# A change to a kernel

A Trainium2 kernel in raw Bass. Each change is traced through the code before it is run; then its result is given, and at the end why.

## The inputs

From the reference program:

~~~python
D_MODEL = 1024
BATCH = 1
SEQ = 128
DEPTH = 2
DEC_BATCH = 1
DEC_SEQ = 128
PAST_LEN = 128
GRID_W = 64
N_EVEN = (DEPTH + 1) // 2
N_ODD = DEPTH // 2
A_W = D_MODEL // 2
DH_A = 64
H_A = A_W // DH_A
NA_KH = 8
NA_KW = 16
QCB = 16
KCB = 32
NCB = GRID_W // QCB
B_W = D_MODEL // 2
DK = 128
DV = 128
H_B = B_W // DK
CONV_K = 3
CHUNK = 64
MIX_W = A_W + B_W
IN_COLS = 3 * A_W + 4 * B_W + 4 * H_B
POOL_WINDOWS = (2, 4, 8, 16)
POOL_G = D_MODEL // len(POOL_WINDOWS)
D_FF = 7 * D_MODEL // 2
N_EXP = 8
TOP_K = 2
EPS = 1e-6
NEG_INF = -1e30
kernel_name = 'hybrid_diffusion_prefix_step'
_drawn_inputs = setup_inputs
def setup_inputs(seed: int = 0) -> dict:
    key = jax.random.key(seed)
    keys = iter(jax.random.split(key, 40))
    def nrm(shape, scale):
        return jax.random.normal(next(keys), shape, jnp.float32) * scale
    d = D_MODEL
    dt = jnp.exp(jax.random.uniform(next(keys), (N_EVEN, 2, H_B), jnp.float32, math.log(1e-3), math.log(1e-1)))
    a_log = jnp.log(jax.random.uniform(next(keys), (N_EVEN, 2, H_B), jnp.float32, 1.0, 16.0))
    return {
        'x_prompt': nrm((BATCH, SEQ, d), 1.0),
        'x_sample': nrm((DEC_BATCH, DEC_SEQ, d), 1.0),
        'cache_k_ctx': nrm((DEC_BATCH, N_EVEN, PAST_LEN, H_A, DH_A), 1.0),
        'cache_v_ctx': nrm((DEC_BATCH, N_EVEN, PAST_LEN, H_A, DH_A), 1.0),
        'state_delta': nrm((DEC_BATCH, N_EVEN, 2, H_B, DK, DV), 0.1),
        'c': nrm((DEC_BATCH, d), 1.0),
        'c_ctx': nrm((d,), 1.0),
        'w_mod': nrm((DEPTH, d, 6 * d), 0.5 * d ** -0.5),
        'b_mod': nrm((DEPTH, 6 * d), 0.02),
        'norm_g': 1.0 + nrm((DEPTH, 2, d), 0.1),
        'final_g': 1.0 + nrm((d,), 0.1),
        'w_in': nrm((N_EVEN, d, IN_COLS), d ** -0.5),
        'conv_w': nrm((N_EVEN, CONV_K, 3 * B_W), CONV_K ** -0.5),
        'a_log': a_log,
        'dt_bias': dt + jnp.log(-jnp.expm1(-dt)),
        'rpb': nrm((N_EVEN, H_A, 2 * NA_KH - 1, 2 * NA_KW - 1), 0.1),
        'o_gain': 1.0 + nrm((N_EVEN, DV), 0.1),
        'w_out': nrm((N_EVEN, MIX_W, d), MIX_W ** -0.5),
        'ffn_gate': nrm((N_EVEN, d, D_FF), d ** -0.5),
        'ffn_up': nrm((N_EVEN, d, D_FF), d ** -0.5),
        'ffn_down': nrm((N_EVEN, D_FF, d), D_FF ** -0.5),
        'pool_w': nrm((N_ODD, len(POOL_WINDOWS), POOL_G, POOL_G), POOL_G ** -0.5),
        'pool_scale': 1.0 + nrm((N_ODD, d), 0.1),
        'w_router': nrm((N_ODD, d, N_EXP), d ** -0.5),
        'moe_gate': nrm((N_ODD, N_EXP, d, D_FF), d ** -0.5),
        'moe_up': nrm((N_ODD, N_EXP, d, D_FF), d ** -0.5),
        'moe_down': nrm((N_ODD, N_EXP, D_FF, d), D_FF ** -0.5),
    }
def setup_inputs(seed=0):
    import zlib
    import numpy as np
    out = dict(_drawn_inputs(seed))
    spreads = {}
    factors = {'rpb': 32.299, 'o_gain': 3.639, 'cache_k_ctx': 3.035}
    for name, (base, spread) in spreads.items():
        noise = np.random.default_rng([zlib.crc32(name.encode()), seed]).standard_normal(out[name].shape)
        drawn = base * np.exp(spread * noise) if base else spread * noise
        out[name] = __import__('jax').numpy.asarray(drawn.astype(out[name].dtype))
    for name, factor in factors.items():
        out[name] = (out[name] * factor).astype(out[name].dtype)
    return out
~~~

## The kernel

This version passes the check below. Parts that the changes do not touch are left out, as marked.

~~~python
from contextlib import ExitStack
import concourse.bass as bass
from concourse import mybir
F32 = mybir.dt.float32
R32 = mybir.dt.float32r
I32 = mybir.dt.int32
U32 = mybir.dt.uint32
BF16 = mybir.dt.bfloat16
ALU = mybir.AluOpType
ACT = mybir.ActivationFunctionType
AX = mybir.AxisListType
P = 128
D = 1024
KT = D // P
NB = 2
H_A, DH_A, A_W = 8, 64, 512
H_B, DK, B_W = 4, 128, 512
GRID_W = 64
# ... lines 19 to 21 left out
D_FF = 3584
NC = D_FF // 512
N_EXP = 8
# ... lines 25 to 28 left out
RAW = 6
# ... lines 30 to 32 left out
WIN = MOD0 + 24
MOD1 = WIN + 14
WOUT = MOD1 + 24
FFN = WOUT + 4
MOE = FFN + 6 * NC
# ... lines 38 to 58 stand in the diff
    return ap.unsqueeze(axis).broadcast_to(shape)
def build(nc, x_prompt, x_sample, cache_k, cache_v, state0, c, c_ctx, w_mod, b_mod, norm_g, final_g,
          w_in, conv_w, a_log, dt_bias, rpb, o_gain, w_out, ffn_gate, ffn_up, ffn_down, pool_w,
          pool_scale, w_router, moe_gate, moe_up, moe_down,
          y_prompt, y_sample, new_k, new_v, new_state):
    top = ExitStack()
    with top:
        def sbuf(stack, name, shape, dt=F32):
            return stack.enter_context(nc.sbuf_tensor(name, [P, *shape], dt))
        s = {n: top.enter_context(nc.semaphore(n)) for n in SEMS}
        raw_full = [top.enter_context(nc.semaphore(f"raw_full{i}")) for i in range(RAW)]
        ps = top.enter_context(nc.psum_tensor("ps", [P, 8, 512], F32))
# ... lines 71 to 78 left out
        rowsA = sbuf(top, "rowsA", [P])
        rowsB = sbuf(top, "rowsB", [P])
# ... lines 81 to 97 left out
        R = sbuf(mixer, "R", [16, P])
# ... lines 99 to 129 left out
        tail = ExitStack()
# ... lines 131 to 134 left out
        hTf1 = sbuf(tail, "hTf1", [KT, 256])
        hTh1 = sbuf(tail, "hTh1", [KT, 256], R32)
        hTl1 = sbuf(tail, "hTl1", [KT, 256], R32)
        sg = sbuf(tail, "sg", [NB, 512])
        hc = sbuf(tail, "hc", [NB, 512])
        hcTh = sbuf(tail, "hcTh", [4, 256], R32)
        hcTl = sbuf(tail, "hcTl", [4, 256], R32)
        zr = sbuf(tail, "zr", [640], R32)
        band = sbuf(tail, "band", [4, P])
        pooling = ExitStack()
        poolw = sbuf(pooling, "poolw", [KT, POOL_G])
# ... lines 146 to 153 stand in the diff
        Sm = sbuf(tail, "Sm", [NB, P], R32)
        iota = sbuf(tail, "iota", [P])
        sup = sbuf(tail, "sup", [P])
        w_rt = sbuf(tail, "w_rt", [KT, N_EXP])
        rt = sbuf(tail, "rt", [16, NB, N_EXP])
        idx8 = sbuf(tail, "idx8", [NB, 8], U32)
        posj = sbuf(tail, "posj", [NB * N_EXP + 1, NB])
        gatej = sbuf(tail, "gatej", [NB * N_EXP + 1, NB])
        gcur = sbuf(tail, "gcur", [NB])
        npass = sbuf(tail, "npass", [1], I32)
        tail.close()
        acc = xn1
# ... lines 166 to 169 left out
        def load(sp, n, k, src, first=False):
            if not first:
                sp.wait_ge(s["lo_ready"], n - RAW + 1)
            sp.dma_start(raw[:, k % RAW], src).then_inc(raw_full[k % RAW], 16)
        def split_hi(act, n, k, turn):
            act.wait_ge(raw_full[k % RAW], 16 * turn)
            act.wait_ge(s["weights_used"], n + 1)
            nc.scalar.activation(w_hi[:, k % SPLIT], raw[:, k % RAW], ACT.Copy).then_inc(s["hi_ready"], 1)
        def split_lo(dve, n, k):
            dve.wait_ge(s["hi_ready"], n + 1)
            nc.vector.tensor_tensor(w_lo[:, k % SPLIT], raw[:, k % RAW], w_hi[:, k % SPLIT].bitcast(F32),
                                    ALU.subtract).then_inc(s["lo_ready"], 1)
        def used(n):
            return n + 1 + SPLIT
        def rows(w, kt0, c0):
            return w.rearrange("(t p) n -> p t n", p=P)[:, kt0:kt0 + 4, bass.ds(c0, 512)]
        def multiply(pe, n, k, xh, xl, kt0, banks, start, stop):
            pe.wait_ge(s["lo_ready"], n + 1)
            for i, (b, bank) in enumerate(banks):
                cut = slice(b * P, b * P + P)
                for t in range(4):
                    st = start and t == 0
                    en = stop and t == 3
                    nc.tensor.matmul(ps[:, bank, :], xh[:, kt0 + t, cut], w_hi[:, k % SPLIT, t, :], start=st, stop=False)
                    nc.tensor.matmul(ps[:, bank, :], xl[:, kt0 + t, cut], w_hi[:, k % SPLIT, t, :], start=False, stop=False)
                    last = nc.tensor.matmul(ps[:, bank, :], xh[:, kt0 + t, cut], w_lo[:, k % SPLIT, t, :],
                                            start=False, stop=en)
            last.then_inc(s["weights_used"], 1)
        @block.sync
        def _(sp):
            def mod_load(l, base, i0):
                def body(i, first=False):
                    for k in range(6):
                        load(sp, base + 6 * i + k, base + k, rows(w_mod[l], 4 * (k % 2), (3 * i + k // 2) * 512), first)
                if i0:
# ... lines 205 to 210 stand in the diff
                    n = WIN + 2 * i + h
                    load(sp, n, n, rows(w_in[0], 4 * h, ch * 512))
            mod_load(1, MOD1, 0)
            for n in range(WOUT, FFN):
                load(sp, n, n, rows(w_out[0], 4 * ((n - WOUT) % 2), (n - WOUT) // 2 * 512))
            def swiglu(n0, gate, up, down):
                for k in range(4):
                    load(sp, n0 + k, k, rows(gate if k < 2 else up, 4 * (k % 2), 0))
                with sp.Fori(1, NC) as cc:
                    m = n0 + 6 * cc - 2
                    for k in range(6):
                        src = (rows(gate if k < 2 else up, 4 * (k % 2), cc * 512) if k < 4 else
                               down.rearrange("(c t p) n -> c p t n", p=P, t=4)[
                                   cc - 1, :, :, (k - 4) * 512:(k - 3) * 512])
                        load(sp, m + k, 4 + k, src)
                for k in range(2):
                    load(sp, n0 + UNITS_E - 2 + k, 4 + k,
                         down.rearrange("(c t p) n -> c p t n", p=P, t=4)[NC - 1, :, :, k * 512:(k + 1) * 512])
# ... lines 229 to 231 left out
            sp.wait_ge(s["npass_ready"], 1)
            passes = nc.sync.value_load(npass[0:1, 0:1], min_val=1, max_val=2)
# ... lines 234 to 242 left out
        def _(pool):
# ... lines 244 to 261 left out
            pool.sem_inc(s["tri_ready"], 1)
# ... lines 263 to 286 left out
            nc.gpsimd.tensor_copy(attn[:, :, :], rep(sm[:, 8], 2, P)).then_inc(s["grep_ready"], 1)
# ... lines 288 to 325 left out
            pool.wait_ge(s["state_stored"], 48)
            nc.gpsimd.memset(zr[:, :].bitcast(F32), 0.0).then_inc(s["zr_ready"], 1)
            def gates(i):
                pool.wait_ge(s["gcol_ready"], i // 2 + 1)
# ... lines 330 to 344 left out
            step(nc.gpsimd.memset(posj[:, :, :], -1.0))
            step(nc.gpsimd.memset(gatej[:, :, :], 0.0))
            nc.gpsimd.iota(iota[:, :], pattern=[[1, P]], base=0, channel_multiplier=0,
                           allow_small_or_imprecise_dtypes=True).then_inc(s["band_ready"], 1)
# ... lines 349 to 354 stand in the diff
            steps = [0]
            def step(ins):
                steps[0] += 1
                ins.then_inc(s["act_step"], 1)
# ... lines 359 to 370 stand in the diff
            fetch(alog[:, :], a_log[0].rearrange("d h -> (d h)").partition_broadcast(P), "small_loaded")
            fetch(dtb[:, :], dt_bias[0].rearrange("d h -> (d h)").partition_broadcast(P), "small_loaded")
            fetch(ogain[:, :], o_gain[0].partition_broadcast(P), "small_loaded")
            fetch(s0[:, :, :, :], state0[0, 0].rearrange("d h k v -> k d h v"), "cache_loaded")
            fetch(kc[:, :], cache_k[0, 0].rearrange("t h d -> t (h d)"), "cache_loaded")
            fetch(vc[:, :], cache_v[0, 0].rearrange("t h d -> t (h d)"), "cache_loaded")
            nh, nr, nd = rpb.shape[1:]
            for qr in range(NROW):
                for kr in range(NROW):
                    src = bass.AP(tensor=rpb.tensor, offset=(nr // 2 + kr - qr) * nd + nd // 2 - (GRID_W - 1),
                                  ap=[[1, GRID_W], [nr * nd, nh], [1, GRID_W]])
                    fetch(bias[qr * GRID_W:(qr + 1) * GRID_W, :, kr * GRID_W:(kr + 1) * GRID_W], src, "bias_loaded")
            act.wait_ge(s["rows_turned"], 1)
            nc.scalar.activation(csil[:, :], ps[:, 7, 0:16], ACT.Silu).then_inc(s["csil_ready"], 1)
            def mod_split(base, l):
                with act.Fori(0, 4) as i:
                    def copy_row(j):
                        act.wait_ge(s["weights_used"], used(base + 6 * i + 2 * j + 1))
                        nc.scalar.activation(m4[0:4, j], ps[0:4, j, :], ACT.Copy).then_inc(s["mod_rows_copied"], 1)
# ... lines 390 to 396 left out
            def norm(i):
                xn = xn0 if i == 0 else xn1
                if i == 0:
                    act.wait_ge(s["x_loaded"], 32)
                else:
                    act.wait_ge(s["x_updated"], i)
                for b in range(NB):
                    nc.scalar.activation(xn[:, b], x[:, b], ACT.Square, accum_out=sumsq[:, b:b + 1])\
# ... lines 405 to 411 stand in the diff
                        last = nc.scalar.activation(hTf[:, t, b * P:b * P + P], ps[:, 4 + 2 * b + t // 4, (t % 4) * P:(t % 4 + 1) * P],
# ... lines 413 to 418 stand in the diff
                        .then_inc(s["h_hi_ready"], 1)
            mod_split(MOD0, 0)
            norm(0)
            act.wait_ge(s["scp_ready"], 1)
            modulate(0, 0, hTf0, hTh0)
            def copy_proj(i):
                kind, _ = WIN_ORDER[i]
                act.wait_ge(s["weights_used"], used(WIN + 2 * i + 1))
                b0 = 4 * (i % 2)
# ... lines 428 to 432 left out
                src = ps[:, b0:b0 + 2, :] if kind in ("av", "z") else ps[:, b0:b0 + 4, 0:256]
                nc.scalar.activation(out, src, ACT.Copy, scale=scale).then_inc(s["proj_saved"], 1)
# ... lines 435 to 528 left out
            def swiglu(n0, turn0, hbase, nb):
                def save_hidden(cnt):
                    for b in range(nb):
                        act.wait_ge(s["h_turned"], cnt + b + 1)
                        nc.scalar.activation(hcTh[:, :, b * P:b * P + P],
                                             ps[:, 2 * b if nb == 2 else 4, :].rearrange("p (t n) -> p t n", n=P), ACT.Copy)\
                            .then_inc(s["hc_hi"], 1)
                def gate_silu(n_gate):
                    act.wait_ge(s["weights_used"], used(n_gate))
                    for b in range(nb):
                        nc.scalar.activation(sg[:, b], ps[:, 2 * b, :], ACT.Silu).then_inc(s["silu_ready"], 1)
                for k in range(4):
                    split_hi(act, n0 + k, k, turn0 + 1)
                gate_silu(n0 + 1)
                with act.Fori(1, NC) as cc:
                    m = n0 + 6 * cc - 2
                    for k in range(6):
                        if k == 2:
                            save_hidden(hbase + nb * (cc - 1))
                        split_hi(act, m + k, 4 + k, turn0 + cc + (4 + k) // RAW)
                        if k == 3:
                            gate_silu(m + 1)
                split_hi(act, n0 + UNITS_E - 2, 4, turn0 + NC)
                save_hidden(hbase + nb * (NC - 1))
                split_hi(act, n0 + UNITS_E - 1, 5, turn0 + NC)
            swiglu(FFN, FFN // RAW, 0, NB)
            norm(2)
            fetch(poolw[:, :, :], pool_w[0].rearrange("g (t p) n -> p (g t) n", p=P), "poolw_loaded")
# ... lines 557 to 563 stand in the diff
                act.wait_ge(s["htok_turned"], b + 1)
# ... lines 565 to 584 stand in the diff
            steps = [0]
            VT = nc.vector.tensor_tensor
            def step(ins):
                steps[0] += 1
                ins.then_inc(s["dve_step"], 1)
                dve.wait_ge(s["dve_step"], steps[0])
            dve.wait_ge(s["rows_turned"], 2)
# ... lines 592 to 599 left out
            VT(csp[:, :, 2:4], cs, csp[:, :, 0:2].bitcast(F32), ALU.subtract).then_inc(s["csplit_ready"], 1)
            def mod_rest(base, l):
                with dve.Fori(0, 4) as i:
                    for k in range(6):
                        split_lo(dve, base + 6 * i + k, base + k)
                    dve.wait_ge(s["mod_cols_turned"], 4 * l + i + 1)
                    VT(mcol[:, l, bass.ds(12 * i, 12), :], ps[:, 3, 0:24].rearrange("p (k b) -> p k b", b=NB),
                       rep(bcol[:, l, bass.ds(12 * i, 12)], 2, NB), ALU.add).then_inc(s["mod_cols_saved"], 1)
                dve.wait_ge(s["mod_cols_saved"], 4 * l + 5)
# ... lines 609 to 617 left out
                dve.sem_inc(s["scp_ready"], 1)
                dve.sem_inc(s["gcol_ready"], 1)
            def norm(i, normalise=True):
                xn = xn0 if i == 0 else xn1
                dve.wait_ge(s["sumsq_ready"], 2 * i + 2)
                nc.vector.tensor_scalar(var[:, :], sumsq[:, :], 1.0 / D, EPS, ALU.mult, ALU.add).then_inc(s["var_ready"], 1)
                dve.wait_ge(s["std_ready"], i + 1)
                step(nc.vector.reciprocal(rstd[:, :], std[:, :]))
# ... lines 626 to 632 stand in the diff
                        last = nc.vector.tensor_scalar(hTf[:, t, b * P:b * P + P], ps[:, 4 + 2 * b, t * P:t * P + P],
# ... lines 634 to 640 stand in the diff
            dve.sem_inc(s["mod_cols_saved"], 1)
            mod_rest(MOD0, 0)
            norm(0)
            modulate(0, 0, hTf0, hTh0, hTl0)
            dve.wait_ge(s["ab_turned"], 1)
            nc.vector.tensor_copy(ab.rearrange("p b n -> p (b n)"), ps[:, 7, 0:32]).then_inc(s["ab_saved"], 1)
# ... lines 647 to 651 left out
            dve.wait_ge(s["small_loaded"], 64)
            step(VT(col(0).rearrange("p (b n) -> p b n", b=NB), ab[:, :, 0:8], rep(dtb[:, :], 1, NB), ALU.add))
            nc.vector.tensor_scalar(col(2), col(0), 0.0, None, ALU.max)
            nc.vector.scalar_tensor_tensor(col(1), col(0), -1.0, col(0), ALU.mult, ALU.max).then_inc(s["soft_in"], 1)
            dve.wait_ge(s["softplus_l"], 1)
            dve.wait_ge(s["soft_in"], 1)
            nc.vector.tensor_scalar(col(9), col(6), 0.5, 0.5, ALU.mult, ALU.add).then_inc(s["beta_ready"], 1)
# ... lines 659 to 663 left out
            for tap in (0, 2):
                for t in range(12):
# ... lines 666 to 669 left out
                    src = b_ch[:, t].rearrange("p (b n) -> p b n", b=NB)
                    dst, src = ((conv_tmp(t)[:, :, 1:P], src[:, :, 0:P - 1]) if tap == 0 else
# ... lines 672 to 716 left out
            nc.vector.scalar_tensor_tensor(qv, qv, DK ** -0.5, LT[:, 0:8], ALU.mult, ALU.mult).then_inc(s["qn_ready"], 1)
# ... lines 718 to 771 left out
            nc.vector.tensor_scalar(sm[:, 15, 0:8], sm[:, 14, 0:8], 1.0 / DK, EPS, ALU.mult, ALU.add).then_inc(s["yss_ready"], 1)
# ... lines 773 to 796 left out
                dve.sem_inc(s["x_updated"], 1)
# ... lines 798 to 800 left out
            def swiglu(n0, hbase, nb):
                def save_hidden(cnt):
                    for b in range(nb):
                        dve.wait_ge(s["hc_hi"], cnt + b + 1)
                        VT(hcTl[:, :, b * P:b * P + P], ps[:, 2 * b if nb == 2 else 4, :].rearrange("p (t n) -> p t n", n=P),
                           hcTh[:, :, b * P:b * P + P].bitcast(F32), ALU.subtract).then_inc(s["hc_lo"], 1)
                def hidden(n_up, cnt):
                    dve.wait_ge(s["weights_used"], used(n_up))
                    for b in range(nb):
                        dve.wait_ge(s["silu_ready"], cnt + b + 1)
                        VT(hc[:, b], sg[:, b], ps[:, 2 * b + 1, :], ALU.mult).then_inc(s["h_ready"], 1)
                for k in range(4):
                    split_lo(dve, n0 + k, k)
                hidden(n0 + 3, hbase)
                with dve.Fori(1, NC) as cc:
                    m = n0 + 6 * cc - 2
                    for k in range(6):
                        if k == 2:
                            save_hidden(hbase + nb * (cc - 1))
                        split_lo(dve, m + k, 4 + k)
                    hidden(m + 3, hbase + nb * cc)
                split_lo(dve, n0 + UNITS_E - 2, 4)
                save_hidden(hbase + nb * (NC - 1))
                split_lo(dve, n0 + UNITS_E - 1, 5)
# ... lines 825 to 829 left out
            VT(band[:, :, :], band[:, :, :], rep(ident[:, :], 1, 4), ALU.subtract).then_inc(s["band_scaled"], 1)
            norm(2)
            for b in range(NB):
                dve.wait_ge(s["pooled"], b + 1)
                VT(hTf1[:, :, b * P:b * P + P], ps[:, 2 * b:2 * b + 2, :].rearrange("p a (c n) -> p (a c) n", n=P),
                   rep(scp[:, 2, :, b], 2, P), ALU.mult).then_inc(s["yp_ready"], 1)
# ... lines 836 to 842 stand in the diff
                last = nc.vector.max(rt[:, 1, b], rt[:, 0, b])
            step(last)
            for b in range(NB):
                last = nc.vector.max_index(idx8[:, b], rt[:, 1, b], rt[:, 0, b])
            step(last)
            VT(rt[:, 5, :, 0:1], rt[:, 1, :, 1:2], rt[:, 1, :, 0:1], ALU.subtract).then_inc(s["route_dd"], 1)
# ... lines 849 to 853 left out
            dve.sem_inc(s["mask_ready"], 1)
            dve.wait_ge(s["route_exp"], 1)
# ... lines 856 to 862 left out
            dve.wait_ge(s["pos_turned"], 1)
# ... lines 864 to 870 left out
            nc.vector.tensor_scalar(npass[:, :], rt[:, 12, 0, 0:1], float(P), 1.0, ALU.is_gt, ALU.add).then_inc(s["npass_ready"], 1)
            for b in range(NB):
                dve.wait_ge(s["htok_hi"], b + 1)
                VT(htok_l[:, b], ps[:, 4 + 2 * b:6 + 2 * b, :].rearrange("p a n -> p (a n)"), htok_h[:, b].bitcast(F32),
                   ALU.subtract).then_inc(s["htok_lo"], 1)
# ... lines 876 to 907 stand in the diff
                step(VT(x[:, b], x[:, b], acc[:, b], ALU.add))
            dve.sem_inc(s["x_updated"], 1)
            norm(4, normalise=False)
            dve.wait_ge(s["finalg_loaded"], 16)
            for b in range(NB):
                last = nc.vector.scalar_tensor_tensor(xn1[:, b], x[:, b], rstd[:, b:b + 1], finalg, ALU.mult, ALU.mult)
            last.then_inc(s["y_ready"], 1)
        @block.tensor
        def _(pe):
            MM = nc.tensor.matmul
            def turn(out, src, n=P):
                return nc.tensor.transpose(out, src, ident[0:n, 0:n])
            pe.sem_inc(s["weights_used"], SPLIT)
            pe.wait_ge(s["consts_ready"], 1)
            pe.wait_ge(s["rows_loaded"], 96)
            turn(ps[:, 7, 0:92], rowsA[0:92, :], 92).then_inc(s["rows_turned"], 1)
            turn(ps[:, 6, 128:224], rowsB[0:96, :], 96).then_inc(s["rows_turned"], 1)
# ... lines 925 to 958 left out
            for i, (kind, _) in enumerate(WIN_ORDER):
                b0 = 4 * (i % 2)
# ... lines 961 to 1122 left out
            for n in range(WOUT, FFN):
                h, cc = (n - WOUT) % 2, (n - WOUT) // 2
# ... lines 1125 to 1136 left out
            def swiglu(n0, hbase, nb, xh, xl, before_last=None):
                down = [(b, (4 + 2 * b) if nb == 2 else 2) for b in range(nb)]
                def gate_up(m, start_k):
                    for k in range(4):
                        banks = [(b, 2 * b + k // 2) for b in range(nb)]
                        multiply(pe, m + k, start_k + k, xh, xl, 4 * (k % 2), banks, k % 2 == 0, k % 2 == 1)
                def down_proj(m, start_k, stop=False):
                    for k in range(2):
                        multiply(pe, m + k, start_k + k, hcTh, hcTl, 0, [(b, bk + k) for b, bk in down], False, stop)
                def turn_hidden(cnt):
                    for b in range(nb):
                        pe.wait_ge(s["h_ready"], cnt + b + 1)
                        for t in range(4):
                            last = turn(ps[:, 2 * b if nb == 2 else 4, t * P:t * P + P], hc[:, b, t * P:t * P + P])
                        last.then_inc(s["h_turned"], 1)
                for _, bk in down:
                    for k in range(2):
                        MM(ps[:, bk + k, :], zr[:, 0:P], zr[:, P:P + 512], start=True, stop=False)
                gate_up(n0, 0)
                turn_hidden(hbase)
                with pe.Fori(1, NC) as cc:
                    m = n0 + 6 * cc - 2
                    if nb == 2:
                        pe.wait_ge(s["hc_lo"], hbase + nb * cc)
                    gate_up(m, 4)
                    pe.wait_ge(s["hc_lo"], hbase + nb * cc)
                    down_proj(m + 4, 8)
                    turn_hidden(hbase + nb * cc)
                if before_last is not None:
                    before_last()
                pe.wait_ge(s["hc_lo"], hbase + nb * NC)
                down_proj(n0 + UNITS_E - 2, 4, stop=True)
            swiglu(FFN, 0, NB, hTh1, hTl1)
            pe.wait_ge(s["band_ready"], 1)
            MM(ps[:, 3, :], ones[:, :], flat(band), start=True, stop=True).then_inc(s["counts_turned"], 1)
            pe.wait_ge(s["band_scaled"], 1)
            for b in range(NB):
                pe.wait_ge(s["xn_ready"], 4 + b + 1)
# ... lines 1175 to 1177 left out
                last.then_inc(s["pooled"], 1)
            pe.wait_ge(s["poolw_loaded"], 16)
            for b in range(NB):
                pe.wait_ge(s["yp_ready"], b + 1)
                for g in range(4):
                    for t in range(2):
                        last = MM(ps[:, 4 + 2 * b + g // 2, (g % 2) * 256:(g % 2 + 1) * 256], hTf1[:, 2 * g + t, b * P:b * P + P],
                                  poolw[:, 2 * g + t, :], start=t == 0, stop=t == 1)
            last.then_inc(s["pool_mixed"], 1)
# ... lines 1187 to 1193 stand in the diff
                for t in range(KT):
                    last = MM(ps[:, 0, 8 * b:8 * b + 8], hTf1[:, t, b * P:b * P + P], w_rt[:, t, :], start=t == 0, stop=t == KT - 1)
            last.then_inc(s["logits_turned"], 1)
            for b in range(NB):
                for t in range(KT):
                    last = turn(ps[:, 4 + 2 * b + t // 4, (t % 4) * P:(t % 4 + 1) * P], hTf1[:, t, b * P:b * P + P])
                last.then_inc(s["htok_turned"], 1)
            pe.wait_ge(s["mask_ready"], 1)
            MM(ps[:, 1, 0:8], sup[:, :], rt[:, 7, 0], start=True, stop=True)
            MM(ps[:, 1, 8:16], ones[:, :], rt[:, 7, 0], start=True, stop=False)
# ... lines 1204 to 1238 stand in the diff
_OUTS = [(1, 128, 1024), (1, 128, 1024), (1, 1, 128, 8, 64), (1, 1, 128, 8, 64), (1, 1, 2, 4, 128, 128)]
def kernel(**inputs):
    import numpy as _np
    import concourse.bacc as _bacc
# ... lines 1243 to 1255 left out
~~~

## The check

Each version is built for the chip and then run in the instruction-level simulator with its race detector on. The run must end, and the outputs must be finite and agree with the reference within bounds. A version can fail by a data race, a semaphore race, a deadlock, NaN or inf, wrong values, a read of memory that it has not written, or a refusal by the build. The simulator fills memory that was never written with NaN and refuses most reads of bytes that still belong to an earlier tile. The race detector takes semaphore waits and drains, with what follows from them, as order. Queue order serves between TensorE's matmuls and transposes, except in the row-tile case below; on another engine it does not order a compute instruction's write after an earlier compute instruction's read, whatever the distance. It also counts as data races, when nothing orders them, two engines on one PSUM bank and 32-partition quadrant, reads included; two matmuls from different row tiles of one tiling mode into one bank and quadrant; and two Pool instructions in which different Q7 cores both read or both write the same 16 partitions, the cores being counted from each operand's start partition. A wait on an engine's compute instruction covers its earlier compute instructions. Most reads of SBUF or PSUM bytes last written under another tensor's name are refused, padding included.

## Change 1, to the kernel above

~~~diff
--- before.py
+++ after.py
@@ -38,21 +38,21 @@
 UNITS_E = 6 * NC
 assert FFN % RAW == 0 and MOE % RAW == 0 and UNITS_E % RAW == 0
 WIN_ORDER = (("b", 3), ("b", 4), ("b", 5), ("aq", 0), ("ak", 1), ("av", 2), ("z", 6))
-SEMS = """tri_ready LT_saved L_beta L_masked L_turned ab_saved ab_turned acc_added acc_zeroed act_step attnT_saved
+SEMS = """LT_saved L_beta L_masked L_turned ab_saved ab_turned acc_added acc_zeroed act_step attnT_saved
 attn_masked attn_turned band_ready band_scaled beta_ready bias_loaded bias_masked cache_loaded
 cols_saved consts_ready conv_done conv_mid conv_sum counts_turned csil_ready csplit_ready ct_ready
 decay_ready diag_ready diff_ready dve_step egc_ready finalg_loaded g_ready gates_saved gates_turned
-gathered gc_saved gc_turned gcol_ready gcrow_turned grep_ready hT_by_scalar hT_by_vector h_hi_ready
-h_lo_ready h_ready h_turned hc_hi hc_lo hi_ready htok_hi htok_lo htok_turned k_saved k_turned
-kd_ready kdf_ready kn_ready ks_turned ktok_saved ktok_turned lo_ready logits_turned m1_saved
-m1_turned mask_ready mod_cols_saved mod_cols_turned mod_rows_copied mx_ready npass_ready o_b_turned
-o_turned oa_ready ob0_ready pT_saved p_exp p_in p_turned pool_mixed pool_step pooled poolw_loaded
-pos_turned proj_saved qn_ready qs_turned rhs_ready route_dd route_exp rows_loaded rows_turned
-rq_ready s_saved scattered scores_turned scp_ready silu_ready silu_z small_loaded soft_in
-softplus_l sq_ready ss_turned st_ready state_saved state_stored state_turned std_ready sumsq_ready
-v_turned var_ready vnew_saved vnew_turned weights_used x1_tmp x_loaded x_updated xg_hi xg_lo
-xn_ready xn_turned xx_saved xx_turned yT_hi yT_lo y_hi y_lo y_ready y_stored y_turned yb_ready
-yp_ready yss_ready ystd_ready z_gained zr_ready""".split()
+gathered_hi gathered_lo gc_saved gc_turned gcol_ready gcrow_turned grep_ready hT_by_scalar
+hT_by_vector h_hi_ready h_lo_ready h_ready h_turned hc_hi hc_lo hi_ready htok_hi htok_lo
+htok_turned k_saved k_turned kd_ready kdf_ready kn_ready ks_turned ktok_saved ktok_turned lo_ready
+logits_turned m1_saved m1_turned mask_ready mod_cols_saved mod_cols_turned mod_rows_copied mx_ready
+npass_ready o_b_turned o_turned oa_ready ob0_ready pT_saved p_exp p_in p_turned pool_mixed
+pool_step pooled poolw_loaded pos_turned proj_saved qn_ready qs_turned result_zeroed rhs_ready
+route_dd route_exp rows_loaded rows_turned rq_ready s_saved scattered scores_turned scp_ready
+silu_ready silu_z small_loaded soft_in softplus_l sq_ready ss_turned st_ready state_saved
+state_stored state_turned std_ready sumsq_ready tri_ready v_turned var_ready vnew_saved vnew_turned
+weights_used x1_tmp x_loaded x_updated xg_hi xg_lo xn_ready xn_turned xx_saved xx_turned yT_hi
+yT_lo y_hi y_lo y_ready y_stored y_turned yb_ready yp_ready yss_ready ystd_ready z_gained zr_ready""".split()
 def rep(ap, axis, n):
     shape = list(ap.shape)
     shape.insert(axis, n)
@@ -146,8 +146,6 @@
         pooling.close()
         htok_h = sbuf(tail, "htok_h", [NB, D], R32)
         htok_l = sbuf(tail, "htok_l", [NB, D], R32)
-        xgTh = sbuf(tail, "xgTh", [KT, P], R32)
-        xgTl = sbuf(tail, "xgTl", [KT, P], R32)
         yh = sbuf(tail, "yh", [D], R32)
         yl = sbuf(tail, "yl", [D], R32)
         ST = sbuf(tail, "ST", [NB, P], R32)
@@ -205,6 +203,13 @@
                     body(0, first=True)
                 with sp.Fori(i0, 4) as i:
                     body(i)
+            for part, src in ((rowsA[0:8, :], c_ctx.rearrange("(k p) -> k p", p=P)),
+                              (rowsA[8:16, :], c[0].rearrange("(k p) -> k p", p=P)),
+                              (rowsA[16:48, :], norm_g.rearrange("l w (k p) -> (l w k) p", p=P)),
+                              (rowsA[48:84, :], conv_w[0].rearrange("i (t p) -> (i t) p", p=P)),
+                              (rowsA[84:92, :], pool_scale[0].rearrange("(k p) -> k p", p=P)),
+                              (rowsB[0:96, :], b_mod.rearrange("l (k p) -> (l k) p", p=P))):
+                sp.dma_start(part, src).then_inc(s["rows_loaded"], 16)
             mod_load(0, MOD0, 1)
             for i, (_, ch) in enumerate(WIN_ORDER):
                 for h in range(2):
@@ -349,6 +354,8 @@
             gates(2)
             gates(3)
             pool.wait_ge(s["xn_turned"], 6)
+            nc.gpsimd.memset(Sm[:, :, :].bitcast(F32), 0.0)
+            nc.gpsimd.memset(gcur[:, :], 0.0)
             nc.gpsimd.memset(acc[:, :, :], 0.0).then_inc(s["acc_zeroed"], 1)
         @block.scalar
         def _(act):
@@ -359,12 +366,7 @@
                 act.wait_ge(s["act_step"], steps[0])
             def fetch(dst, src, name):
                 act.dma_start(dst, src).then_inc(s[name], 16)
-            fetch(rowsA[0:8, :], c_ctx.rearrange("(k p) -> k p", p=P), "rows_loaded")
-            fetch(rowsA[8:16, :], c[0].rearrange("(k p) -> k p", p=P), "rows_loaded")
-            fetch(rowsA[16:48, :], norm_g.rearrange("l w (k p) -> (l w k) p", p=P), "rows_loaded")
-            fetch(rowsA[48:84, :], conv_w[0].rearrange("i (t p) -> (i t) p", p=P), "rows_loaded")
-            fetch(rowsA[84:92, :], pool_scale[0].rearrange("(k p) -> k p", p=P), "rows_loaded")
-            fetch(rowsB[0:96, :], b_mod.rearrange("l (k p) -> (l k) p", p=P), "rows_loaded")
+            act.wait_ge(s["rows_loaded"], 96)
             fetch(x[:, 0], x_prompt[0], "x_loaded")
             fetch(x[:, 1], x_sample[0], "x_loaded")
             fetch(w_ab[:, :, :], w_in[0].rearrange("(t p) n -> p t n", p=P)[:, :, 7 * 512:7 * 512 + 16], "small_loaded")
@@ -405,7 +407,7 @@
                         .then_inc(s["sumsq_ready"], 1)
                 act.wait_ge(s["var_ready"], i + 1)
                 nc.scalar.activation(std[:, :], var[:, :], ACT.Sqrt).then_inc(s["std_ready"], 1)
-            def modulate(m, i, hTf, hTh):
+            def modulate(m, i, hTf, hTh=None):
                 for b in range(NB):
                     act.wait_ge(s["xn_turned"], 2 * m + b + 1)
                     for t in range(4, KT):
@@ -413,6 +415,8 @@
                                                     ACT.Identity, scale=scp[:, i, t, b:b + 1],
                                                     bias=mcol[:, i // 2, 24 * (i % 2) + t, b:b + 1])
                     last.then_inc(s["hT_by_scalar"], 1)
+                    if hTh is None:
+                        continue
                     act.wait_ge(s["hT_by_scalar"], 2 * m + b + 1)
                     act.wait_ge(s["hT_by_vector"], 2 * m + b + 1)
                     nc.scalar.activation(hTh[:, :, b * P:b * P + P], hTf[:, :, b * P:b * P + P], ACT.Copy)\
@@ -557,7 +561,7 @@
             save_gate(2)
             norm(3)
             fetch(w_rt[:, :, :], w_router[0].rearrange("(t p) e -> p t e", p=P), "poolw_loaded")
-            modulate(2, 3, hTf1, hTh1)
+            modulate(2, 3, hTf1)
             save_gate(3)
             fetch(finalg, final_g.partition_broadcast(P), "finalg_loaded")
             for b in range(NB):
@@ -565,20 +569,53 @@
                 nc.scalar.activation(htok_h[:, b], ps[:, 4 + 2 * b:6 + 2 * b, :], ACT.Copy).then_inc(s["htok_hi"], 1)
             act.wait_ge(s["route_dd"], 1)
             nc.scalar.activation(rt[:, 5, :, 1:2], rt[:, 5, :, 0:1], ACT.Exp).then_inc(s["route_exp"], 1)
-            def save_gathered(cnt):
-                act.wait_ge(s["gathered"], cnt)
-                nc.scalar.activation(xgTh.rearrange("p (a c) n -> p a (c n)", c=4), ps[:, 6:8, :], ACT.Copy)\
-                    .then_inc(s["xg_hi"], 1)
+            def save_gathered(q, cnt):
+                act.wait_ge(s["gathered_hi"], cnt)
+                nc.scalar.activation(hTh1[:, :, q * P:q * P + P].rearrange("p (a c) n -> p a c n", c=4),
+                                     ps[:, 6:8, :].rearrange("p a (c n) -> p a c n", n=P), ACT.Copy).then_inc(s["xg_hi"], 1)
+            def save_result(n_last):
+                act.wait_ge(s["weights_used"], used(n_last))
+                nc.scalar.activation(yh.rearrange("p (a n) -> p a n", n=512), ps[:, 2:4, :], ACT.Copy).then_inc(s["y_hi"], 1)
+            def expert(n0, turn0, hbase, q, j):
+                def save_hidden(cnt):
+                    act.wait_ge(s["h_turned"], cnt + 1)
+                    nc.scalar.activation(hcTh[:, :, 0:P], ps[:, 4, :].rearrange("p (t n) -> p t n", n=P), ACT.Copy)\
+                        .then_inc(s["hc_hi"], 1)
+                def gate_silu(n_gate):
+                    act.wait_ge(s["weights_used"], used(n_gate))
+                    nc.scalar.activation(sg[:, 0], ps[:, 0, :], ACT.Silu).then_inc(s["silu_ready"], 1)
+                def chunk(cc, peeled):
+                    m = n0 + 6 * cc - 2
+                    for k in range(6):
+                        if k == 2:
+                            save_hidden(hbase + cc - 1)
+                            if peeled == 2:
+                                save_gathered(1 - q, j + 2)
+                        split_hi(act, m + k, 4 + k, turn0 + cc + (4 + k) // RAW)
+                        if k == 3:
+                            gate_silu(m + 1)
+                for k in range(4):
+                    split_hi(act, n0 + k, k, turn0 + 1)
+                    if k == 1:
+                        save_result(n0 - 1)
+                gate_silu(n0 + 1)
+                chunk(1, 1)
+                chunk(2, 2)
+                with act.Fori(3, NC) as cc:
+                    chunk(cc, 0)
+                split_hi(act, n0 + UNITS_E - 2, 4, turn0 + NC)
+                save_hidden(hbase + NC - 1)
+                split_hi(act, n0 + UNITS_E - 1, 5, turn0 + NC)
             act.wait_ge(s["npass_ready"], 1)
             passes = nc.scalar.value_load(npass[0:1, 0:1], min_val=1, max_val=2)
-            save_gathered(1)
+            save_gathered(0, 1)
+            act.wait_ge(s["result_zeroed"], 1)
             with act.Fori(0, passes) as p:
-                with act.Fori(0, N_EXP) as e:
-                    j = p * N_EXP + e
-                    swiglu(MOE + UNITS_E * j, MOE // RAW + NC * j, NB * NC + NC * j, 1)
-                    save_gathered(j + 2)
-                    act.wait_ge(s["weights_used"], used(MOE + UNITS_E * j + UNITS_E - 1))
-                    nc.scalar.activation(yh.rearrange("p (a n) -> p a n", n=512), ps[:, 2:4, :], ACT.Copy).then_inc(s["y_hi"], 1)
+                with act.Fori(0, N_EXP // 2) as e2:
+                    for q in range(2):
+                        j = p * N_EXP + e2 * 2 + q
+                        expert(MOE + UNITS_E * j, MOE // RAW + NC * j, NB * NC + NC * j, q, j)
+            save_result(MOE + UNITS_E * N_EXP * passes - 1)
             norm(4)
         @block.vector
         def _(dve):
@@ -626,7 +663,7 @@
                 if normalise:
                     for b in range(NB):
                         nc.vector.tensor_scalar(xn[:, b], x[:, b], rstd[:, b:b + 1], None, ALU.mult).then_inc(s["xn_ready"], 1)
-            def modulate(m, i, hTf, hTh, hTl):
+            def modulate(m, i, hTf, hTh=None, hTl=None):
                 for b in range(NB):
                     dve.wait_ge(s["xn_turned"], 2 * m + b + 1)
                     for t in range(4):
@@ -634,7 +671,7 @@
                                                        scp[:, i, t, b:b + 1], mcol[:, i // 2, 24 * (i % 2) + t, b:b + 1],
                                                        ALU.mult, ALU.add)
                     last.then_inc(s["hT_by_vector"], 1)
-                for b in range(NB):
+                for b in range(NB if hTh is not None else 0):
                     dve.wait_ge(s["h_hi_ready"], 2 * m + b + 1)
                     VT(hTl[:, :, b * P:b * P + P], hTf[:, :, b * P:b * P + P], hTh[:, :, b * P:b * P + P].bitcast(F32),
                        ALU.subtract).then_inc(s["h_lo_ready"], 1)
@@ -836,7 +873,7 @@
             dve.wait_ge(s["pool_mixed"], 1)
             update(2, None)
             norm(3)
-            modulate(2, 3, hTf1, hTh1, hTl1)
+            modulate(2, 3, hTf1)
             dve.wait_ge(s["logits_turned"], 1)
             step(nc.vector.tensor_copy(rt[:, 0].rearrange("p b e -> p (b e)"), ps[:, 0, 0:16]))
             for b in range(NB):
@@ -876,32 +913,73 @@
             def slots(j):
                 VT(ST[:, :, :], rep(iota[:, :], 1, NB), posj[:, j, :].unsqueeze(2).broadcast_to([P, NB, P]),
                    ALU.is_equal).then_inc(s["st_ready"], 1)
-            def save_gathered(cnt):
-                dve.wait_ge(s["gathered"], cnt)
-                nc.vector.tensor_copy(xgTl.rearrange("p (a c) n -> p a (c n)", c=4), ps[:, 0:2, :]).then_inc(s["xg_lo"], 1)
+            def save_gathered(q, cnt):
+                dve.wait_ge(s["gathered_lo"], cnt)
+                nc.vector.tensor_copy(hTl1[:, :, q * P:q * P + P].rearrange("p (a c) n -> p a c n", c=4),
+                                      ps[:, 6:8, :].rearrange("p a (c n) -> p a c n", n=P)).then_inc(s["xg_lo"], 1)
+            def save_result(cnt):
+                dve.wait_ge(s["y_hi"], cnt)
+                VT(yl.rearrange("p (a n) -> p a n", n=512), ps[:, 2:4, :],
+                   yh.rearrange("p (a n) -> p a n", n=512).bitcast(F32), ALU.subtract).then_inc(s["y_lo"], 1)
+            def collect(b, cnt):
+                dve.wait_ge(s["scattered"], cnt)
+                out = acc[:, b].rearrange("p (h n) -> p h n", n=512)
+                nc.vector.scalar_tensor_tensor(out, ps[:, 6:8, :], gcur[:, b:b + 1], out, ALU.mult, ALU.add)\
+                    .then_inc(s["acc_added"], 1)
+            def expert(n0, hbase, q, j):
+                def save_hidden(cnt):
+                    dve.wait_ge(s["hc_hi"], cnt + 1)
+                    VT(hcTl[:, :, 0:P], ps[:, 4, :].rearrange("p (t n) -> p t n", n=P),
+                       hcTh[:, :, 0:P].bitcast(F32), ALU.subtract).then_inc(s["hc_lo"], 1)
+                def hidden(n_up, cnt):
+                    dve.wait_ge(s["weights_used"], used(n_up))
+                    dve.wait_ge(s["silu_ready"], cnt + 1)
+                    VT(hc[:, 0], sg[:, 0], ps[:, 1, :], ALU.mult).then_inc(s["h_ready"], 1)
+                def chunk(cc, peeled):
+                    m = n0 + 6 * cc - 2
+                    for k in range(6):
+                        if k == 2:
+                            save_hidden(hbase + cc - 1)
+                            if peeled == 1:
+                                collect(0, 2 * j + 1)
+                        if k == 4 and peeled == 1:
+                            collect(1, 2 * j + 2)
+                            dve.wait_ge(s["acc_added"], 2 * j + 2)
+                            nc.vector.tensor_copy(Sm.rearrange("p b n -> p (b n)"), ps[:, 5, 0:NB * P])
+                            nc.vector.tensor_copy(gcur[:, :], gatej[:, j, :]).then_inc(s["s_saved"], 1)
+                        if k == 4 and peeled == 2:
+                            save_gathered(1 - q, j + 2)
+                        if not (peeled == 1 and k == 0):
+                            split_lo(dve, m + k, 4 + k)
+                    hidden(m + 3, hbase + cc)
+                for k in range(4):
+                    split_lo(dve, n0 + k, k)
+                    if k == 1:
+                        save_result(j + 1)
+                        slots(j + 1)
+                split_lo(dve, n0 + 4, 4)
+                hidden(n0 + 3, hbase)
+                chunk(1, 1)
+                chunk(2, 2)
+                with dve.Fori(3, NC) as cc:
+                    chunk(cc, 0)
+                split_lo(dve, n0 + UNITS_E - 2, 4)
+                save_hidden(hbase + NC - 1)
+                split_lo(dve, n0 + UNITS_E - 1, 5)
             dve.wait_ge(s["npass_ready"], 1)
             passes = nc.vector.value_load(npass[0:1, 0:1], min_val=1, max_val=2)
             dve.wait_ge(s["acc_zeroed"], 1)
             slots(0)
-            save_gathered(1)
+            save_gathered(0, 1)
             with dve.Fori(0, passes) as p:
-                with dve.Fori(0, N_EXP) as e:
-                    j = p * N_EXP + e
-                    nc.vector.tensor_copy(Sm.rearrange("p b n -> p (b n)"), ps[:, 5, 0:NB * P])
-                    nc.vector.tensor_copy(gcur[:, :], gatej[:, j, :]).then_inc(s["s_saved"], 1)
-                    swiglu(MOE + UNITS_E * j, NB * NC + NC * j, 1)
-                    slots(j + 1)
-                    save_gathered(j + 2)
-                    dve.wait_ge(s["y_hi"], j + 1)
-                    VT(yl.rearrange("p (a n) -> p a n", n=512), ps[:, 2:4, :],
-                       yh.rearrange("p (a n) -> p a n", n=512).bitcast(F32), ALU.subtract).then_inc(s["y_lo"], 1)
-                    for i, b in enumerate((1, 0)):
-                        dve.wait_ge(s["scattered"], 2 * j + i + 1)
-                        b0 = 0 if b else 6
-                        ab_ = acc[:, b].rearrange("p (h n) -> p h n", n=512)
-                        nc.vector.scalar_tensor_tensor(ab_, ps[:, b0:b0 + 2, :], gcur[:, b:b + 1], ab_, ALU.mult, ALU.add)\
-                            .then_inc(s["acc_added"], 1)
-                    dve.wait_ge(s["acc_added"], 2 * j + 2)
+                with dve.Fori(0, N_EXP // 2) as e2:
+                    for q in range(2):
+                        j = p * N_EXP + e2 * 2 + q
+                        expert(MOE + UNITS_E * j, NB * NC + NC * j, q, j)
+            save_result(passes * N_EXP + 1)
+            collect(0, passes * (2 * N_EXP) + 1)
+            collect(1, passes * (2 * N_EXP) + 2)
+            dve.wait_ge(s["acc_added"], passes * (2 * N_EXP) + 2)
             dve.wait_ge(s["gates_saved"], 4)
             for b in range(NB):
                 step(VT(acc[:, b], acc[:, b], gate_bc[:, b], ALU.mult))
@@ -1187,7 +1265,8 @@
             gates(2)
             turn_xn(2, 3, xn1)
             gates(3)
-            pe.wait_ge(s["h_lo_ready"], 6)
+            pe.wait_ge(s["hT_by_vector"], 6)
+            pe.wait_ge(s["hT_by_scalar"], 6)
             pe.wait_ge(s["gates_saved"], 4)
             pe.wait_ge(s["poolw_loaded"], 32)
             for b in range(NB):
@@ -1204,35 +1283,84 @@
             MM(ps[:, 1, 8:16], sup[:, :], rt[:, 7, 1], start=False, stop=True)
             MM(ps[:, 1, 16:24], ones[:, :], rt[:, 7, 0], start=True, stop=False)
             MM(ps[:, 1, 16:24], ones[:, :], rt[:, 7, 1], start=False, stop=True).then_inc(s["pos_turned"], 1)
-            def gather(cnt):
+            def gather_hi(cnt):
                 pe.wait_ge(s["st_ready"], cnt)
                 for b in range(NB):
                     turn(ps[:, 5, b * P:b * P + P], ST[:, b].bitcast(F32))
-                for tok, bank0 in ((htok_h, 6), (htok_l, 0)):
-                    for t in range(KT):
-                        for b in range(NB):
-                            last = MM(ps[:, bank0 + t // 4, (t % 4) * P:(t % 4 + 1) * P], tok[:, b, t * P:t * P + P], ST[:, b],
-                                      start=b == 0, stop=b == 1)
-                last.then_inc(s["gathered"], 1)
+                gather_part(htok_h, "gathered_hi")
+            def gather_part(tok, name):
+                for t in range(KT):
+                    for b in range(NB):
+                        last = MM(ps[:, 6 + t // 4, (t % 4) * P:(t % 4 + 1) * P], tok[:, b, t * P:t * P + P], ST[:, b],
+                                  start=b == 0, stop=b == 1)
+                last.then_inc(s[name], 1)
+            def scatter(b):
+                for h in range(2):
+                    MM(ps[:, 6 + h, :], Sm[:, b], yh[:, 512 * h:512 * h + 512], start=True, stop=False)
+                    last = MM(ps[:, 6 + h, :], Sm[:, b], yl[:, 512 * h:512 * h + 512], start=False, stop=True)
+                last.then_inc(s["scattered"], 1)
+            def expert(n0, hbase, q, j):
+                def gate_up(m, start_k, k_from, k_to):
+                    for k in range(k_from, k_to):
+                        multiply(pe, m + k, start_k + k, hTh1, hTl1, 4 * (k % 2), [(q, k // 2)], k % 2 == 0, k % 2 == 1)
+                def down_proj(m, start_k, stop=False):
+                    for k in range(2):
+                        multiply(pe, m + k, start_k + k, hcTh, hcTl, 0, [(0, 2 + k)], False, stop)
+                def turn_hidden(cnt):
+                    pe.wait_ge(s["h_ready"], cnt + 1)
+                    for t in range(4):
+                        last = turn(ps[:, 4, t * P:t * P + P], hc[:, 0, t * P:t * P + P])
+                    last.then_inc(s["h_turned"], 1)
+                pe.wait_ge(s["xg_hi"], j + 1)
+                pe.wait_ge(s["xg_lo"], j + 1)
+                gate_up(n0, 0, 0, 4)
+                pe.wait_ge(s["y_lo"], j + 1)
+                scatter(0)
+                for k in range(2):
+                    MM(ps[:, 2 + k, :], zr[:, 0:P], zr[:, P:P + 512], start=True, stop=False)
+                turn_hidden(hbase)
+                for cc in (1, 2):
+                    m = n0 + 6 * cc - 2
+                    gate_up(m, 4, 0, 2)
+                    if cc == 1:
+                        pe.wait_ge(s["acc_added"], 2 * j + 1)
+                        scatter(1)
+                    else:
+                        pe.wait_ge(s["xg_hi"], j + 2)
+                        gather_part(htok_l, "gathered_lo")
+                    gate_up(m, 4, 2, 4)
+                    pe.wait_ge(s["hc_lo"], hbase + cc)
+                    down_proj(m + 4, 8)
+                    turn_hidden(hbase + cc)
+                    if cc == 1:
+                        pe.wait_ge(s["s_saved"], j + 1)
+                        gather_hi(j + 2)
+                with pe.Fori(3, NC) as cc:
+                    m = n0 + 6 * cc - 2
+                    gate_up(m, 4, 0, 4)
+                    pe.wait_ge(s["hc_lo"], hbase + cc)
+                    down_proj(m + 4, 8)
+                    turn_hidden(hbase + cc)
+                pe.wait_ge(s["hc_lo"], hbase + NC)
+                down_proj(n0 + UNITS_E - 2, 4, stop=True)
             pe.wait_ge(s["npass_ready"], 1)
             passes = nc.tensor.value_load(npass[0:1, 0:1], min_val=1, max_val=2)
             pe.wait_ge(s["htok_lo"], 2)
-            gather(1)
+            gather_hi(1)
+            pe.wait_ge(s["xg_hi"], 1)
+            gather_part(htok_l, "gathered_lo")
+            for k in range(2):
+                MM(ps[:, 2 + k, :], zr[:, 0:P], zr[:, P:P + 512], start=True, stop=True)
+            pe.sem_inc(s["result_zeroed"], 1)
             with pe.Fori(0, passes) as p:
-                with pe.Fori(0, N_EXP) as e:
-                    j = p * N_EXP + e
-                    pe.wait_ge(s["xg_hi"], j + 1)
-                    pe.wait_ge(s["xg_lo"], j + 1)
-                    pe.wait_ge(s["s_saved"], j + 1)
-                    swiglu(MOE + UNITS_E * j, NB * NC + NC * j, 1, xgTh, xgTl, before_last=lambda: gather(j + 2))
-                    pe.wait_ge(s["y_lo"], j + 1)
-                    for b, bank0 in ((1, 0), (0, 6)):
-                        pe.wait_ge(s["xg_lo"] if b else s["xg_hi"], j + 2)
-                        for h in range(2):
-                            MM(ps[:, bank0 + h, :], Sm[:, b], yh[:, 512 * h:512 * h + 512], start=True, stop=False)
-                            last = MM(ps[:, bank0 + h, :], Sm[:, b], yl[:, 512 * h:512 * h + 512], start=False, stop=True)
-                        last.then_inc(s["scattered"], 1)
-                    pe.wait_ge(s["acc_added"], 2 * j + 2)
+                with pe.Fori(0, N_EXP // 2) as e2:
+                    for q in range(2):
+                        j = p * N_EXP + e2 * 2 + q
+                        expert(MOE + UNITS_E * j, NB * NC + NC * j, q, j)
+            pe.wait_ge(s["y_lo"], passes * N_EXP + 1)
+            scatter(0)
+            pe.wait_ge(s["acc_added"], passes * (2 * N_EXP) + 1)
+            scatter(1)
 _INS = ["x_prompt", "x_sample", "cache_k_ctx", "cache_v_ctx", "state_delta", "c", "c_ctx", "w_mod", "b_mod", "norm_g",
         "final_g", "w_in", "conv_w", "a_log", "dt_bias", "rpb", "o_gain", "w_out", "ffn_gate", "ffn_up", "ffn_down",
         "pool_w", "pool_scale", "w_router", "moe_gate", "moe_up", "moe_down"]
~~~

### Trace

1. Hunks in order.
 - SEMS: `gathered` becomes `gathered_hi` and `gathered_lo`; `result_zeroed` is added.
 - SBUF: `xgTh` and `xgTl` go (8 KiB), so `yh`, `yl`, `ST`, `Sm`, `iota` and later names move down 8 KiB.
 - SP now issues the six `rowsA`/`rowsB` DMAs; ACT waits `rows_loaded` 96 before its own fetches.
 - Pool: memsets of `Sm` and `gcur` before that of `acc`.
 - ACT/DVE `modulate`: the hi/lo halves are optional and skipped for m=2; PE waits `hT_by_vector` and `hT_by_scalar` at 6.
 - MoE: `expert` replaces `swiglu`. Gathered tokens go to half q of `hTh1`/`hTl1` through banks 6,7. The result of expert j-1 is saved and scattered inside expert j, and chunks 1 and 2 are peeled. A prologue zeroes banks 2,3, and an epilogue scatters the last result.

2. Row loads. Six DMAs give 6*16 = 96, and both PE and ACT wait for 96, the full count. The SP DMAs wait on nothing, so no cycle arises. Closed.

3. Layout. `pooling` holds `poolw`, 8*256*4 = 8192 bytes, and `htok_h` is 2*1024*4 = 8192 bytes at the same place. Does the shift put `yh` on `poolw`? No: `yh` comes after `htok_l`. The moved names now cover other mixer bytes. The mixer's list and the Pool lines before the `posj` memset are left out, so that order cannot be settled from the print.

4. `modulate(2, 3, hTf1)`. `hT_by_vector` and `hT_by_scalar` rise by 2 per call, so they are 6 after the third. PE waits for both before reading `hTf1` and before turning into banks 4..7. `h_hi_ready` and `h_lo_ready` have no later waiter in the printed lines. Closed.

5. Zero seeds. At j=0 `scatter(0)` reads `Sm`, and `collect(0, 1)` reads `gcur` and `acc`. Pool's `acc_zeroed` sits on the memset after those of `Sm` and `gcur`, and a wait on it covers the earlier ones. DVE waits it before `slots(0)`, and PE's scatter waits `y_lo`, which DVE raises later. The seeds are ordered.

6. Gather in the prologue. `gather_hi(1)` writes banks 5,6,7 after `htok_lo` 2, so the readers of 4..7 are done. ACT copies 6,7 after `gathered_hi` 1. PE waits `xg_hi` 1 before `htok_l` overwrites them, and DVE waits `gathered_lo` 1. The first write to `hTh1` half 0 comes after PE's FFN reads, covered by that wait. Closed.

7. Zeroing the result. PE issues `MM(ps[:, 2 + k, :], zr[:, 0:P], zr[:, P:P + 512], start=True, stop=True)` twice, then `pe.sem_inc(s["result_zeroed"], 1)`. The increment is not on a matmul, and neither a drain nor a wait stands between them. The PSUM page of the Trainium skill says that a sequencer increment after a matmul can fire with the matmul in flight; its rule is to put the increment on the producing instruction or on a drain. Does another wait order ACT's read?
 - ACT: `act.wait_ge(s["result_zeroed"], 1)`, then `split_hi` for n0 and n0+1, then `save_result(n0 - 1)`. With n0 = MOE its wait is `used(MOE - 1)` = MOE+SPLIT, which is the initial SPLIT plus all MOE earlier units, reached at the end of the FFN.
 - `split_hi` for MOE+1 waits MOE+2, which is no more than MOE+SPLIT when SPLIT is at least 2. SPLIT's line is left out; slot use needs it to divide 6, so it is 1, 2, 3 or 6, and only 1 would bring in an expert matmul.
 - `xg_hi` is ACT's own work from before the zeroing, and `gathered_lo` was raised before it too.
 So ACT's read of banks 2,3 rests on `result_zeroed` alone. That pair is a TensorE write and a ScalarE read of the same bank and quadrants. The suspicion stands.

8. The other `sem_inc` calls. In the printed code `dve.sem_inc(s["x_updated"], 1)` follows `step(...)`, which waits for completion; `pe.sem_inc(s["weights_used"], SPLIT)` publishes no data. The new call has no such protection.

9. Expert j=0, PE. `gate_up` fills banks 0 and 1. `y_lo` 1 is then waited, `scatter(0)` writes 6,7 (their reader finished with `xg_lo` 1) and raises `scattered` to 1. Banks 2,3 are re-zeroed after `y_lo`, which follows ACT's and DVE's reads. `turn_hidden` waits `h_ready` 15, with hbase = 14 from the FFN.

10. Chunk 1. DVE does n0+4 early, skips it at k=0, and at k=2 runs `collect(0, 1)`. PE waits `acc_added` 1 and issues `scatter(1)`. DVE's `collect(1, 2)` at k=4 comes after units k=2,3 are split; PE needs no later unit before that scatter. DVE waits `acc_added` 2, copies `Sm` from bank 5 and raises `s_saved`. PE's `gather_hi(2)` waits `s_saved` 1 and `st_ready` 2. `slots(1)` rewrote `ST` after DVE had waited `gathered_lo` 1. No cycle.

11. Chunk 2. ACT at k=2 waits `h_turned` 16 and then `gathered_hi` 2, both raised by the end of PE's chunk 1. PE waits `xg_hi` 2, gathers lo, and DVE copies at k=4 into half 1-q. That half was last read by expert j-1, or at j=0 by the FFN. Closed.

12. Middle and last trips. At j=3, q=1, the counts are `scattered` 7 and 8, and `xg_hi` 4 then 5. At j=7 with one pass, `slots(8)` indexes `posj` within 17. With two passes the top index is 16, also legal. Does `yh` get overwritten too early? ACT waits `used(n0 - 1)`, past the earlier scatter(1).

13. Epilogue with one pass. `y_hi` and `y_lo` reach 9, `scattered` 17 and 18, `acc_added` 17 and 18. DVE's final wait is 16+2 = 18, and PE waits 17 before `scatter(1)`. Closed.

14. Weighing. Slots, halves and counts agree, so neither a deadlock nor wrong arithmetic is expected. The first fault met is step 7, ACT's read of PSUM banks 2,3 against PE's zeroing matmuls behind a bare `sem_inc`. It depends on the detector not taking the bare increment as completion. The unseen mixer overlap of step 3 is a lesser risk of the same kind. The forecast is a data race, with a fair chance that the increment is accepted as order.

Verdict before the run: it fails with a data race (chance of passing: 42 in 100).

### Result

The version failed with a data race.

~~~text
PsumBankConflict: PSUM bank conflict (core 0): Activation READ(ps) and the earlier PE WRITE(ps) both use PSUM bank 2, partitions 0-31, and nothing orders them: the earlier instruction is PE instruction #2932 and engine Activation is only synchronized with PE instructions through #2915.
Prior Instruction I-4629 :  PE Matmult out=[dt.float32@ps_set+1024:[[4096, 128], [1, 512]]] in=[dt.float32r@zr_set+128:[[640, 128], [1, 512]], dt.float32r@zr_set:[[640, 128], [1, 128]]] start_tensor_calc=True stop_tensor_calc=True tile_size=(128, 128) tile_position=(0, 0) 
Current Instruction I-1293 : ACT Activation wait:S[weights_used]>=R[Activation_tmp_1290] out=[dt.float32r@yh_set:[[1024, 128], [1, 1024]]] in=[dt.float32@ps_set+1024:[[4096, 128], [1, 1024]], 0, 1, 0] func=ActivationFunctionType.Copy  update:S[y_hi]++1
~~~

## Trying a fix

Step 7 found this fault. The message pairs Activation's read of `ps` bank 2 into `yh` with PE matmul #2932, one of the zeroing pair over `zr`; PE is covered only through #2915. `result_zeroed` must be raised by the second matmul, whose completion covers both.

~~~diff
--- before.py
+++ after.py
@@ -1351,6 +1351,6 @@
             gather_part(htok_l, "gathered_lo")
             for k in range(2):
-                MM(ps[:, 2 + k, :], zr[:, 0:P], zr[:, P:P + 512], start=True, stop=True)
-            pe.sem_inc(s["result_zeroed"], 1)
+                last = MM(ps[:, 2 + k, :], zr[:, 0:P], zr[:, P:P + 512], start=True, stop=True)
+            last.then_inc(s["result_zeroed"], 1)
             with pe.Fori(0, passes) as p:
                 with pe.Fori(0, N_EXP // 2) as e2:
~~~

ACT's existing wait for `result_zeroed` 1 now covers both zeroing matmuls, in banks 2 and 3; DVE follows through `y_hi`. The count stays 1, no space is added, and the matmuls need nothing from ACT after that wait, so no cycle arises. The reuse of banks 4 to 7, `Sm` and the token halves recounts clean. A later fault hidden by the early stop, or one resting on left-out lines, is the remaining risk. Chance of passing: 87 in 100.

The patched version passed the check.

The run confirms that the moved increment closes the race and that no second fault lay behind it under the check; the patched version was not run on a chip. It cures the fault, adds no more order than the wait already asked for, and gives up no part of the change. The cause's "must be raised by the second matmul" is too strict: an increment on a drain after both matmuls would also serve.

## Why change 1 failed

The deciding rule is in the PSUM page of the Trainium skill: an increment run by the sequencer waits only for dispatch of earlier engine instructions, so one behind a matmul, with neither a completion wait nor a drain between, does not show the matmul complete. One on the second matmul covers the first, since matmuls complete in program order.

Before the change, ACT copied banks 2 and 3 into `yh` only after `used(MOE + UNITS_E * j + UNITS_E - 1)`, a count raised by matmuls issued after the zeroing ones.

A chip can be harmed too: the page gives `PSUM_COLLISION` and wrong read data if the two overlap, and otherwise ACT may read old contents, which the zeros in `Sm` and `gcur` keep out of `acc` as long as they are finite. Whether the two overlap in time on a chip was not tested.

The trace in hindsight. Step 7 decided it, and reached the reported pair by the right cause. The result settles the doubt left in steps 7 and 14: the detector does not take the bare increment as completion. The patched version also settles step 3's doubt about the moved buffers as far as the check goes, because it differs from the failing version only in where the increment sits; step 3 itself rested on left-out lines. Step 7's bound on SPLIT rested on a left-out line too; the message agrees with it.

To carry over. When a change adds a compute engine's write that another engine reads behind a semaphore, as PE's write to PSUM here, check that the increment is attached to the producing instruction (the last matmul here), to a later compute instruction of that engine or to a drain, or follows a completion wait or a drain, and, where it is not, whether any other wait of the reader covers the write.
